# A change to a kernel

A Trainium2 kernel in raw Bass. Each change is traced through the code before it is run; then its result is given, and at the end why.

## The inputs

From the reference program:

~~~python
D_MODEL = 1024
BATCH = 1
SEQ = 512
DEPTH = 1
DEC_BATCH = 1
DEC_SEQ = 64
PAST_LEN = 512
CHUNK = 64
HEAD_DIM = 64
A_HEADS = 8
A_KV_HEADS = 2
A_GROUP = A_HEADS // A_KV_HEADS
WINDOW = 128
WIN_CHUNKS = WINDOW // CHUNK
B_HEADS = 4
D_FF = 2816
ROPE_THETA = 10000.0
RMS_EPS = 1e-6
Q_BLOCK = 128
A_Q_COLS = A_HEADS * HEAD_DIM
A_KV_COLS = A_KV_HEADS * HEAD_DIM
B_QK_COLS = 2 * B_HEADS * HEAD_DIM
B_V_COLS = B_HEADS * 2 * HEAD_DIM
IN_COLS = A_Q_COLS + 2 * A_KV_COLS + 2 * B_QK_COLS + B_V_COLS
MIX_WIDTH = A_Q_COLS + B_V_COLS
SCALE = HEAD_DIM ** -0.5
NEG = -1e30
kernel_name = "hybrid_swa_sink_diff_attn_macaron_step"
~~~

The reference program's inputs, by name, type and shape:

~~~text
x_prompt: float32 [1, 512, 1024]
x_sample: float32 [1, 64, 1024]
cache_a_k: float32 [1, 1, 128, 2, 64]
cache_a_v: float32 [1, 1, 128, 2, 64]
cache_b_k: float32 [1, 1, 512, 8, 64]
cache_b_v: float32 [1, 1, 512, 4, 128]
ffn1_norm: float32 [1, 1024]
ffn1_w_gate: float32 [1, 1024, 2816]
ffn1_w_up: float32 [1, 1024, 2816]
ffn1_w_down: float32 [1, 2816, 1024]
mix_norm: float32 [1, 1024]
w_in: float32 [1, 1024, 2304]
attn_sinks: float32 [1, 8]
lambda_q1: float32 [1, 64]
lambda_k1: float32 [1, 64]
lambda_q2: float32 [1, 64]
lambda_k2: float32 [1, 64]
subln_norm: float32 [1, 128]
w_out: float32 [1, 1024, 1024]
ffn2_norm: float32 [1, 1024]
ffn2_w_gate: float32 [1, 1024, 2816]
ffn2_w_up: float32 [1, 1024, 2816]
ffn2_w_down: float32 [1, 2816, 1024]
final_norm: float32 [1024]
~~~

## The kernel

This version passes the check below. Parts that the changes do not touch are left out, as marked.

~~~python
import concourse.bass as bass
import numpy as np
from concourse import mybir
from contextlib import ExitStack
FP32 = mybir.dt.float32
FP32R = mybir.dt.float32r
ALU = mybir.AluOpType
ACT = mybir.ActivationFunctionType
AX = mybir.AxisListType
P = 128
D_MODEL, D_FF = 1024, 2816
SEQ, DEC = 512, 64
TOK = SEQ + DEC
HALF = TOK // 2
CHUNK, HEAD = 64, 64
PAST, A_PAST = 512, 128
KD = D_MODEL // P
KF = D_FF // P
KF_HALF = KF // 2
PAIRS = 4
B_HEADS = 4
SEQ_TILES = SEQ // P
TOK_TILES = SEQ_TILES + 1
V_COLS = 640
V_HALF = V_COLS // 2
V_K = KD // 2
SLOT = KF_HALF * P
RAW_SLOTS, SPLIT_SLOTS = 4, 2
EPS = 1e-6
NEG = -1e30
SCALE = HEAD ** -0.5
LAM_INIT = 0.2
BANK = 512
TILES = ["ka", "qa0", "qa1", "qa2", "qa3"] + [f"{n}b{h}" for h in range(B_HEADS) for n in "kq"]
V_BLOCKS = 4
FILL_START, FILL_A, FILL_B, LEAD = 3, (2, 2, 2, 3), (3.2, 3.2, 3.2, 2), 3
FFN_BLOCKS = 2 * KF + 2 * KD
W_V = FFN_BLOCKS
W_TILES = W_V + V_BLOCKS
W_OUT = W_TILES + len(TILES)
W_FFN2 = W_OUT + KD
BLOCKS = W_FFN2 + FFN_BLOCKS
def block_width(w):
    if W_V <= w < W_TILES:
        return V_K * V_HALF
    for first in (0, W_FFN2):
        if first + 2 * KF <= w < first + FFN_BLOCKS:
            return KF_HALF * P
    return KD * P
# ... lines 50 to 55 left out
    events, done, owed, ended = [], [0], [0], [False]
    steps = (len(TILES) + 1) * KD - 1
    def step():
        heads = sum(e[0] == "L" for e in events)
        if done[0] >= min(steps, len(TILES) * KD + PAIRS + heads):
            return False
        events.append(("k", done[0] // KD, done[0] % KD))
        done[0] += 1
        return True
    def fill(n):
        owed[0] += n
        if events[-1][0] != "k" and ended[0]:
            ended[0] = False
            return
        while owed[0] >= 1 and step():
            owed[0] -= 1
            if done[0] % KD == 0:
                ended[0] = True
                break
    def score(n):
        kind, t, _ = units[n]
        last = TILES.index(f"qa{t}" if kind[0] == "A" else f"qb{t}")
        while done[0] < (last + 1) * KD + LEAD and step():
            owed[0] = max(owed[0] - 1, 0)
        events.append(("S", n))
# ... lines 81 to 91 left out
        for part in range(parts):
# ... lines 93 to 117 left out
UNITS, ROUNDS, EVENTS = make_schedule()
def leaves_after(n, part):
    kind, _, i = UNITS[n]
    return kind[1:] == "s" or (kind == "A" and i == 1 and part == 1) or (kind == "B" and i == SEQ_TILES - 1)
def hybrid_step(nc, a, o):
    stack = ExitStack()
    with stack:
        def sb(name, shape, dt=FP32, where=stack):
            return where.enter_context(nc.sbuf_tensor(name, shape, dt))
        def sem(name):
            return stack.enter_context(nc.semaphore(name))
        res = sb("res", [P, KD, TOK])
# ... lines 130 to 134 left out
        rrow = sb("rrow", [P, TOK])
        sq = sb("sq", [P, TOK])
        ssq = sb("ssq", [P, TOK])
        ones = sb("ones", [P, P])
        eps = sb("eps", [P, 1])
        gains = sb("gains", [P, 4, KD])
        with ExitStack() as ffn_mem:
            h_hi = sb("h_hi", [P, KF, TOK], FP32R, ffn_mem)
            h_lo = sb("h_lo", [P, KF, TOK], FP32R, ffn_mem)
            gate = sb("gate", [P, TOK], FP32, ffn_mem)
            up = sb("up", [P, TOK], FP32, ffn_mem)
        with ExitStack() as att_mem:
            def am(name, shape, dt=FP32):
                return sb(name, shape, dt, att_mem)
# ... lines 149 to 178 left out
        gsub = small[:, 20:21]
        lvec = small[:, 21:21 + 4 * HEAD].rearrange("p (n d) -> p n d", n=4)
        acc = stack.enter_context(nc.psum_tensor("acc", [P, 8, BANK], FP32))
        NORM_BANK = 4
        x_in = [sem(f"x_in{i}") for i in range(2)]
        gains_in = sem("gains_in")
        consts_in = sem("consts_in")
        cache_in = sem("cache_in")
# ... lines 187 to 189 left out
        block_used = sem("block_used")
        set_up = sem("set_up")
        ssq_zero = sem("ssq_zero")
        sq_ready = sem("sq_ready")
        ssq_added = sem("ssq_added")
        uhi_ready = sem("uhi_ready")
        u_ready = sem("u_ready")
        res_ready = sem("res_ready")
        sum_done = sem("sum_done")
        rms_done = sem("rms_done")
        r_ready = sem("r_ready")
        g_out = sem("g_out")
        silu_done = sem("silu_done")
        u_out = sem("u_out")
        h_full = sem("h_full")
        hhi_ready = sem("hhi_ready")
        h_ready = sem("h_ready")
# ... lines 207 to 232 left out
        mix_ready = sem("mix_ready")
        kv_stored = sem("kv_stored")
        k_stored = [sem(f"k_stored{h}") for h in range(B_HEADS)]
        y_ready = sem("y_ready")
        y_stored = sem("y_stored")
        block = stack.enter_context(nc.Block())
        def norms_u(phase):
            return KD * phase
        T_BANK, O_BANK = 6, 7
        V_BANK = [4, 5, 6, 7, 3]
        TOK_SUM_BANK = 2
        def tile_bank(b):
            return T_BANK if b == 1 else 0
        def tile_users(b):
            name = TILES[b]
            return [n for n, u in enumerate(UNITS) if u[0] != "L" and (
                name == "ka" and u[0][0] == "A" or name == f"qa{u[1]}" and u[0][0] == "A"
                or name[1] == "b" and int(name[2]) == u[1] and u[0][0] == "B")]
# ... lines 251 to 261 left out
        def wait_outputs_left(pe, n):
            if UNITS[n][0][0] == "A":
                pe.wait_ge(mix_ready, mix_count[n])
            else:
                pe.wait_ge(o_copied, copy_count[n])
        def mix_tile(n):
            return UNITS[n][1] + (PAIRS if UNITS[n][0] == "L" else 0)
        def pair(n):
            return 2 + 2 * (order_at[n] % 2)
        def wait_scores_banks(pe, n):
            if order_at[n] < 2:
                return
            former = bank_order[order_at[n] - 2]
            if UNITS[former][0] == "L":
                pe.wait_ge(mix_ready, mix_count[former])
            else:
                pe.wait_ge(exp_done, score_at[former] + 1)
        @block.sync
        def _(sp):
            def load_block(base, i, per, j, src, width, first=False):
                w = base + per * i + j
                slot = (base + j) % RAW_SLOTS
                if not first:
                    sp.wait_ge(split_ready, w - RAW_SLOTS + 1)
                sp.dma_start(raw[slot][:, 0:width], src).then_inc(raw_in[slot], 16)
            sp.dma_start(gains[:], a["gains"]).then_inc(gains_in, 16)
            sp.dma_start(res[:, 0:4, :], a["x"][:, 0:4, :]).then_inc(x_in[0], 16)
            for w in range(RAW_SLOTS):
                if w == 2:
                    sp.dma_start(res[:, 4:8, :], a["x"][:, 4:8, :]).then_inc(x_in[1], 16)
                load_block(w, 0, 0, 0, a["w1gu"][w // 2, :, w % 2, :], KD * P, first=True)
            def ffn_loads(base, gu, dn, first):
                with sp.Fori(first, KF // 2) as i:
                    for j in range(4):
                        load_block(base, i, 4, j, a[gu][2 * i + j // 2, :, j % 2, :], KD * P)
                with sp.Fori(0, KD // 2) as i:
                    for j in range(4):
                        load_block(base + 2 * KF, i, 4, j, a[dn][2 * i + j // 2, :, j % 2, :], KF_HALF * P)
# ... lines 300 to 334 left out
                    sp.dma_start(o["bk_p"][h], k_b[:, h % 2, :]).then_inc(k_stored[h], 16)
                    sp.dma_start(o["bk_s"], k_all_b[:, :, PAST:PAST + DEC]).then_inc(kv_stored, 16)
            ffn_loads(W_FFN2, "w2gu", "w2d", 0)
            for d in range(KD):
                sp.wait_ge(y_ready, d + 1)
                sp.dma_start(o["y"][:, d, :], res[:, d, :]).then_inc(y_stored, 16)
            sp.wait_ge(y_stored, 16 * KD)
            sp.wait_ge(kv_stored, KV_STORES)
            for h in range(B_HEADS):
                sp.wait_ge(k_stored[h], 16)
        @block.tensor
        def _(pe):
            def block_ready(w):
                pe.wait_ge(split_ready, w + 1)
            def feature_products(bank, slot, k_in_slot, hi, lo, k, first, last):
                col = k_in_slot * P
                for n, (w_part, x_part) in enumerate(((w_hi, hi), (w_hi, lo), (w_lo, hi))):
                    for t in range(2):
                        m = nc.tensor.matmul(acc[:, bank + t, 0:HALF], w_part[slot][:, col:col + P],
                                             x_part[:, k, t * HALF:(t + 1) * HALF],
                                             start=first and n == 0, stop=last and n == 2)
                return m
            def norm_sums(norm, bank):
                pe.wait_ge(ssq_added, KD * (norm + 1))
                for t in range(2):
                    m = nc.tensor.matmul(acc[:, bank + t, 0:HALF], ones[:], ssq[:, t * HALF:(t + 1) * HALF],
                                         start=True, stop=True)
                m.then_inc(sum_done, 1)
            def gate_up(base, i, ffn, peeled):
                for j in range(2):
                    for part in range(2):
                        q = 2 * j + part
                        block_ready(base + 4 * i + q)
                        bank = 2 * q
                        if not peeled or i > 0:
                            pe.wait_ge((g_out, u_out)[part], KF * ffn + 2 * i + j - 1)
                        elif ffn and j == 0:
                            pe.wait_ge(res_ready, 2 * KD - 1 + part)
                        elif j == 1 and part == 0:
                            pe.wait_ge(rms_done, NORMS_BEFORE[ffn] + 1)
                        for k in range(KD):
                            if peeled and q == 0:
                                pe.wait_ge(u_ready, norms_u(2 * ffn) + k + 1)
                            m = feature_products(bank, (base + q) % SPLIT_SLOTS, k, u_hi, u_lo, k,
                                                 k == 0, k == KD - 1)
                        m.then_inc(block_used, 1)
                        if peeled and q == 0:
                            norm_sums(2 * ffn, NORM_BANK)
            def ffn(base, ffn_no):
                gate_up(base, 0, ffn_no, True)
                with pe.Fori(1, KF // 2) as i:
                    gate_up(base, i, ffn_no, False)
                down = base + 2 * KF
                def down_pair(i, peeled):
                    for j in range(2):
                        if not peeled:
                            pe.wait_ge(res_ready, DOWNS_BEFORE[ffn_no] + 2 * i + j - 1)
                        for c in range(2):
                            q = 2 * j + c
                            block_ready(down + 4 * i + q)
                            for kk in range(KF_HALF):
                                k = c * KF_HALF + kk
                                if peeled and j == 0:
                                    pe.wait_ge(h_ready, KF * ffn_no + k + 1)
                                m = feature_products(2 * j, (down + q) % SPLIT_SLOTS, kk, h_hi, h_lo, k,
                                                     k == 0, k == KF - 1)
                            m.then_inc(block_used, 1)
                pe.wait_ge(u_out, KF * ffn_no + KF - 1)
                down_pair(0, True)
                with pe.Fori(1, KD // 2) as i:
                    down_pair(i, False)
            pe.wait_ge(set_up, 2)
            ffn(0, 0)
            for c in range(2):
                for kc in range(2):
                    w = W_V + 2 * c + kc
# ... lines 411 to 530 left out
            def heads_back(n):
                h = UNITS[n][1]
                wait_scores_banks(pe, n)
                pe.wait_ge(ob_ready, h + 1)
                bank = pair(n)
                for tt in range(SEQ_TILES):
                    nc.tensor.transpose(acc[:, bank, tt * P:(tt + 1) * P], o_b[:, h % 2, tt, :], ident[:])
                nc.tensor.transpose(acc[:, bank + 1, 0:DEC], o_b[0:DEC, h % 2, SEQ_TILES, :],
                                    ident[0:DEC, 0:DEC]).then_inc(ob_turned, 1)
            def out_step(d, k):
                bank = 2 * (d % 2)
                if k == 0:
                    block_ready(W_OUT + d)
                    if d >= 2:
                        pe.wait_ge(res_ready, KD + d - 1)
                    elif d == 0:
                        pe.wait_ge(x_out, len(TILES))
                    else:
                        pe.wait_ge(exp_done, len(score_order))
                        pe.wait_ge(mix_ready, mix_count[bank_order[-1]])
                if d == 0:
                    pe.wait_ge(mix_ready, max(c for n, c in mix_count.items() if mix_tile(n) == k))
                m = feature_products(bank, (W_OUT + d) % SPLIT_SLOTS, k, mix_hi, mix_lo, k, k == 0, k == KD - 1)
                if k == KD - 1:
                    m.then_inc(block_used, 1)
# ... lines 556 to 581 left out
                for k in range(KD):
                    out_step(d, k)
            ffn(W_FFN2, 1)
            norm_sums(3, NORM_BANK)
        @block.scalar
        def _(act):
            def hi_part(w, width, w_static):
                act.wait_ge(raw_in[w_static % RAW_SLOTS], 16 * arrivals(w, w_static))
                if w_static >= SPLIT_SLOTS:
                    act.wait_ge(block_used, w - SPLIT_SLOTS + 1)
                nc.scalar.activation(w_hi[w_static % SPLIT_SLOTS][:, 0:width],
                                     raw[w_static % RAW_SLOTS][:, 0:width], ACT.Copy).then_inc(hi_ready, 1)
            def arrivals(w, w_static):
                if isinstance(w, int):
                    return w // RAW_SLOTS + 1
                return w_static // RAW_SLOTS + 1 + w.iteration
            class Later:
                def __init__(self, first, i):
                    self.first, self.iteration = first, i
                def __sub__(self, n):
                    return self.first - n + 4 * self.iteration
            def square(d):
                act.wait_ge(ssq_added, square.before + d)
                nc.scalar.activation(sq[:], res[:, d, :], ACT.Square).then_inc(sq_ready, 1)
            def rms(count, bank):
                act.wait_ge(sum_done, count + 1)
                nc.scalar.activation(rrow[:, :].rearrange("p (t n) -> p t n", t=2), acc[:, bank:bank + 2, 0:HALF],
                                     ACT.Sqrt, scale=1.0 / D_MODEL, bias=eps[:, 0:1]).then_inc(rms_done, 1)
            def u_hi_part(norm, d):
                nc.scalar.activation(u_hi[:, d, :], res[:, d, :], ACT.Copy,
                                     scale=gains[:, norm, d:d + 1]).then_inc(uhi_ready, 1)
            def static_wait():
                act.wait_ge(gains_in, 16)
            act.wait_ge(gains_in, 16)
            act.wait_ge(set_up, 2)
            for d in range(KD):
                act.wait_ge(x_in[d // 4], 16)
                u_hi_part(0, d)
                if d == 0:
                    hi_part(0, block_width(0), 0)
                square.before = 0
                square(d)
                if d == 0:
                    hi_part(1, block_width(1), 1)
            def gate_up(base, i, ffn_no, last=False):
                for j in range(2):
                    for part in range(2):
                        q = 2 * j + part
                        w_static = base + q + 2
                        w = Later(w_static, i) if not isinstance(i, int) else w_static + 4 * i
                        width = block_width(w) if isinstance(w, int) else KD * P
                        hi_part(w, width, w_static)
                        if part == 0:
                            if isinstance(i, int) and i == 0 and j == 0:
                                rms(NORMS_BEFORE[ffn_no], NORM_BANK)
                            act.wait_ge(g_out, KF * ffn_no + 2 * i + j + 1)
                            nc.scalar.activation(gate[:], gate[:], ACT.Silu).then_inc(silu_done, 1)
                        else:
                            act.wait_ge(h_full, KF * ffn_no + 2 * i + j + 1)
                            static_wait()
                            nc.scalar.activation(h_hi[:, 2 * i + j, :], up[:], ACT.Copy).then_inc(hhi_ready, 1)
            def residual_next(norm, d, count):
                act.wait_ge(res_ready, count + d + 1)
                act.wait_ge(ssq_added, KD * norm + d)
                static_wait()
                if norm < 3:
                    nc.scalar.activation(u_hi[:, d, :], res[:, d, :], ACT.Copy,
                                         scale=gains[:, norm, bass.ds(d, 1)]).then_inc(uhi_ready, 1)
                nc.scalar.activation(sq[:], res[:, d, :], ACT.Square).then_inc(sq_ready, 1)
            def ffn(base, ffn_no):
                gate_up(base, 0, ffn_no)
                with act.Fori(1, KF // 2 - 1) as i:
                    gate_up(base, i, ffn_no)
                gate_up(base, KF // 2 - 1, ffn_no)
                down = base + 2 * KF
                def down_pair(i):
                    for j in range(2):
                        for c in range(2):
                            w_static = down + 2 * j + c + 2
                            w = Later(w_static, i) if not isinstance(i, int) else w_static + 4 * i
                            if not isinstance(w, int) or w < BLOCKS:
                                hi_part(w, block_width(w) if isinstance(w, int) else SLOT, w_static)
                        residual_next(2 * ffn_no + 1, 2 * i + j, DOWNS_BEFORE[ffn_no])
                with act.Fori(0, KD // 2 - 1) as i:
                    down_pair(i)
                down_pair(KD // 2 - 1)
# ... lines 668 to 753 left out
            def root(n):
                h = UNITS[n][1]
                act.wait_ge(ss_ready, h + 1)
                nc.scalar.activation(ss_o[:, 1, h % 2, 0:TOK_TILES], ss_o[:, 0, h % 2, 0:TOK_TILES], ACT.Sqrt,
                                     scale=1.0 / P, bias=eps[:, 0:1]).then_inc(ss_root, 1)
            def mix_hi_b(n):
                h = UNITS[n][1]
                act.wait_ge(ob_turned, h + 1)
                act.wait_ge(coef_ready, 1)
                bank = pair(n)
                nc.scalar.activation(mix_hi[:, PAIRS + h, 0:SEQ], acc[:, bank, :], ACT.Copy, scale=lam[:, 6:7])
                nc.scalar.activation(mix_hi[:, PAIRS + h, SEQ:TOK], acc[:, bank + 1, 0:DEC], ACT.Copy,
                                     scale=lam[:, 6:7]).then_inc(mixhi_ready, 1)
# ... lines 767 to 782 left out
                hi_part(w + 2, block_width(w + 2), w + 2)
                residual_next(2, d, KD)
            ffn(W_FFN2, 1)
            rms(NORMS_BEFORE[1] + 1, NORM_BANK)
        @block.vector
        def _(dve):
            chain = [0]
            def then(ins):
                chain[0] += 1
                ins.then_inc(dv, 1)
                dve.wait_ge(dv, chain[0])
            def lo_part(w, width, w_static):
                dve.wait_ge(hi_ready, w + 1)
                nc.vector.tensor_tensor(w_lo[w_static % SPLIT_SLOTS][:, 0:width], raw[w_static % RAW_SLOTS][:, 0:width],
                                        w_hi[w_static % SPLIT_SLOTS][:, 0:width].bitcast(FP32),
                                        ALU.subtract).then_inc(split_ready, 1)
            def u_lo_part(norm, d):
                nc.vector.scalar_tensor_tensor(out=u_lo[:, d, :], in0=res[:, d, :], scalar=gains[:, norm, bass.ds(d, 1)],
                                               in1=u_hi[:, d, :].bitcast(FP32), op0=ALU.mult,
                                               op1=ALU.subtract).then_inc(u_ready, 1)
# ... lines 803 to 805 left out
            for d in range(KD):
                dve.wait_ge(uhi_ready, d + 1)
                u_lo_part(0, d)
                if d < 2:
                    lo_part(d, block_width(d), d)
            def halves(t):
                return t.rearrange("p (t n) -> p t n", t=2)
            def gate_up(base, i, ffn_no):
                for j in range(2):
                    f = 2 * i + j
                    for part in range(2):
                        q = 2 * j + part
                        w = base + 4 * i + q + 2
                        lo_part(w, block_width(w) if isinstance(w, int) else KD * P, base + q + 2)
                        bank = 2 * q
                        dve.wait_ge(block_used, w - 1)
                        if part == 0:
                            if isinstance(i, int) and i == 0 and j == 0:
                                dve.wait_ge(rms_done, NORMS_BEFORE[ffn_no] + 1)
                                nc.vector.reciprocal(rrow[:], rrow[:]).then_inc(r_ready, 1)
                                dve.wait_ge(r_ready, NORMS_BEFORE[ffn_no] + 1)
                            nc.vector.tensor_tensor(halves(gate[:, :]), acc[:, bank:bank + 2, 0:HALF], halves(rrow[:, :]),
                                                    ALU.mult).then_inc(g_out, 1)
                        else:
                            nc.vector.tensor_tensor(halves(up[:, :]), acc[:, bank:bank + 2, 0:HALF], halves(rrow[:, :]),
                                                    ALU.mult).then_inc(u_out, 1)
                            dve.wait_ge(u_out, KF * ffn_no + f + 1)
                            dve.wait_ge(silu_done, KF * ffn_no + f + 1)
                            nc.vector.tensor_tensor(up[:], up[:], gate[:], ALU.mult).then_inc(h_full, 1)
                            dve.wait_ge(h_full, KF * ffn_no + f + 1)
                            dve.wait_ge(hhi_ready, KF * ffn_no + f + 1)
                            nc.vector.tensor_tensor(h_lo[:, f, :], up[:], h_hi[:, f, :].bitcast(FP32),
                                                    ALU.subtract).then_inc(h_ready, 1)
            def next_u(norm, d):
                dve.wait_ge(uhi_ready, norms_u(norm) + d + 1)
                u_lo_part(norm, d)
            def ffn(base, ffn_no):
                gate_up(base, 0, ffn_no)
                with dve.Fori(1, KF // 2 - 1) as i:
                    gate_up(base, i, ffn_no)
                gate_up(base, KF // 2 - 1, ffn_no)
                down = base + 2 * KF
                def down_pair(i):
                    for j in range(2):
                        d = 2 * i + j
                        for c in range(2):
                            w = down + 4 * i + 2 * j + c + 2
                            if not isinstance(w, int) or w < BLOCKS:
                                lo_part(w, block_width(w) if isinstance(w, int) else SLOT, down + 2 * j + c + 2)
                        dve.wait_ge(block_used, down + 4 * i + 2 * j + 2)
                        nc.vector.scalar_tensor_tensor(out=halves(res[:, d, :]), in0=acc[:, 2 * j:2 * j + 2, 0:HALF],
                                                       scalar=0.5, in1=halves(res[:, d, :]), op0=ALU.mult,
                                                       op1=ALU.add).then_inc(res_ready, 1)
                        if ffn_no == 0:
                            next_u(1, d)
                with dve.Fori(0, KD // 2 - 1) as i:
                    down_pair(i)
                down_pair(KD // 2 - 1)
# ... lines 864 to 984 left out
            def head_squares(n):
                t = UNITS[n][1]
                dve.wait_ge(o_squared, 2 * t + 2)
                nc.vector.tensor_reduce(ss_o[:, 0, t % 2, 0:TOK_TILES], sq_o[:], AX.X,
                                        ALU.add).then_inc(ss_ready, 1)
            def head_norm(n):
                h = UNITS[n][1]
                head_squares(n)
                dve.wait_ge(ss_root, h + 1)
                then(nc.vector.reciprocal(ss_o[:, 2, h % 2, 0:TOK_TILES], ss_o[:, 1, h % 2, 0:TOK_TILES]))
                for tt in range(TOK_TILES):
                    m = nc.vector.tensor_scalar(o_b[:, h % 2, tt, :], o_b[:, h % 2, tt, :],
                                                ss_o[:, 2, h % 2, tt:tt + 1], None, ALU.mult)
                m.then_inc(ob_ready, 1)
            def heads_back(n):
                h = UNITS[n][1]
                bank = pair(n)
                dve.wait_ge(mixhi_ready, h + 1)
                nc.vector.scalar_tensor_tensor(out=mix_lo[:, PAIRS + h, 0:SEQ], in0=acc[:, bank, :], scalar=lam[:, 6:7],
                                               in1=mix_hi[:, PAIRS + h, 0:SEQ].bitcast(FP32), op0=ALU.mult,
                                               op1=ALU.subtract)
                nc.vector.scalar_tensor_tensor(out=mix_lo[:, PAIRS + h, SEQ:TOK], in0=acc[:, bank + 1, 0:DEC],
                                               scalar=lam[:, 6:7], in1=mix_hi[:, PAIRS + h, SEQ:TOK].bitcast(FP32),
                                               op0=ALU.mult, op1=ALU.subtract).then_inc(mix_ready, 1)
# ... lines 1009 to 1033 left out
            for h in range(B_HEADS):
                dve.wait_ge(k_stored[h], 16)
            ffn(W_FFN2, 1)
            dve.wait_ge(rms_done, NORMS_BEFORE[1] + 2)
            nc.vector.reciprocal(rrow[:], rrow[:]).then_inc(r_ready, 1)
            dve.wait_ge(r_ready, NORMS_BEFORE[1] + 2)
            for d in range(KD):
                nc.vector.scalar_tensor_tensor(out=res[:, d, :], in0=res[:, d, :], scalar=gains[:, 3, d:d + 1],
                                               in1=rrow[:], op0=ALU.mult, op1=ALU.mult).then_inc(y_ready, 1)
        @block.gpsimd
        def _(gp):
            steps = [0]
            def then(ins):
                steps[0] += 1
                ins.then_inc(gp_step, 1)
                gp.wait_ge(gp_step, steps[0])
            def sums(norm, times, loop=False):
                if norm:
                    gp.wait_ge(sum_done, SUMS_BEFORE[norm])
                nc.gpsimd.memset(ssq[:], 0.0).then_inc(ssq_zero, 1)
                gp.wait_ge(ssq_zero, norm + 1)
                with gp.Fori(0, KD) as d:
                    gp.wait_ge(sq_ready, KD * norm + d + 1)
                    gp.wait_ge(ssq_added, KD * norm + d)
                    nc.gpsimd.tensor_tensor(ssq[:], ssq[:], sq[:], ALU.add).then_inc(ssq_added, 1)
            sums(0, KD)
            sums(1, KD)
            gp.wait_ge(block_used, FFN_BLOCKS)
            nc.gpsimd.memset(q_diag[:], 0.0).then_inc(zeroed, 1)
            gp.wait_ge(r_ready, 3)
            gp.wait_ge(consts_in, 48)
            for c in range(2):
                nc.gpsimd.tensor_tensor(trig_r[:, c, :], trig[:, c, :], rrow[:], ALU.mult).then_inc(trig_ready, 1)
            gp.wait_ge(trig_ready, 2)
            gp.wait_ge(zeroed, 1)
            for b, name in enumerate(TILES):
# ... lines 1070 to 1100 left out
                                then(m)
                m.then_inc(rope_done, 1)
                gp.wait_ge(rope_done, b + 1)
            sums(2, KD)
            sums(3, KD)
KV_STORES = 16 * 8
NORMS_BEFORE = (0, 3)
SUMS_BEFORE = (0, 1, 3, 4)
DOWNS_BEFORE = (0, 2 * KD)
last_round = {u: r for r, (u, _) in enumerate(ROUNDS)}
units_bs = [n for n, u in enumerate(UNITS) if u[0] == "Bs"]
HEAD_ORDER = np.concatenate([np.arange(0, 16), np.arange(32, 48), np.arange(16, 32), np.arange(48, 64)])
def kernel(**inputs):
# ... lines 1114 to 1117 left out
    def tiled(w, cols):
        k, n = w.shape
        return w.reshape(k // P, P, n // cols, cols).transpose(2, 1, 0, 3).reshape(n // cols, P, -1)
    def gate_up(g, u):
        return np.stack([tiled(g, P), tiled(u, P)], axis=2)
    def down(w):
        t = tiled(w, P).reshape(KD, P, 2, -1)
        return t
    def per_partition(v):
        return v.reshape(-1, P).T
# ... lines 1128 to 1132 left out
    def head_cols(w, heads):
        return np.concatenate([w[:, h * HEAD + HEAD_ORDER] for h in heads], axis=1)
# ... lines 1135 to 1143 left out
    def keys(c, heads):
        c = c[:, :, HEAD_ORDER]
        return c.transpose(1, 2, 0).reshape(heads // 2, P, -1)
# ... lines 1147 to 1149 left out
    dims = np.tile(HEAD_ORDER, 2)
# ... lines 1151 to 1154 left out
    sink_s = np.concatenate([np.tile(sinks[0:4], (HEAD, 1)), np.tile(sinks[4:8], (HEAD, 1))], axis=0)
    lam = np.concatenate([x[n][0] for n in ("lambda_q1", "lambda_k1", "lambda_q2", "lambda_k2")])[None]
    small = np.concatenate([np.tile(sink_p, (P, 1)), sink_s, x["subln_norm"][0][:, None], np.tile(lam, (P, 1))], axis=1)
    gains = np.stack([per_partition(x[n].reshape(-1)) for n in ("ffn1_norm", "mix_norm", "ffn2_norm", "final_norm")],
                     axis=1)
# ... lines 1160 to 1176 left out
    a = {k: nc.dram_tensor(f"in_{k}", v.shape, mybir.dt.from_np(v.dtype), kind="ExternalInput").ap()
         for k, v in arrays.items()}
    o = {k: nc.dram_tensor(f"out_{k}", s, FP32, kind="ExternalOutput").ap() for k, s in outs.items()}
# ... lines 1180 to 1183 left out
    def keys_back(k, heads):
        return k.reshape(heads, HEAD, -1)[:, back].transpose(2, 0, 1)
# ... lines 1186 to 1195 left out
~~~

## The check

Each version is built for the chip and then run in the instruction-level simulator with its race detector on. The run must end, and the outputs must be finite and agree with the reference within bounds. A version can fail by a data race, a semaphore race, a deadlock, NaN or inf, wrong values, a read of memory that it has not written, or a refusal by the build. The simulator fills memory that was never written with NaN and refuses most reads of bytes that still belong to an earlier tile.

## Change 1, to the kernel above

~~~diff
--- before.py
+++ after.py
@@ -40,6 +40,8 @@
 W_OUT = W_TILES + len(TILES)
 W_FFN2 = W_OUT + KD
 BLOCKS = W_FFN2 + FFN_BLOCKS
+WARM_UP = 12
+Y_GP = 2
 def block_width(w):
     if W_V <= w < W_TILES:
         return V_K * V_HALF
@@ -179,8 +181,8 @@
         gsub = small[:, 20:21]
         lvec = small[:, 21:21 + 4 * HEAD].rearrange("p (n d) -> p n d", n=4)
         acc = stack.enter_context(nc.psum_tensor("acc", [P, 8, BANK], FP32))
-        NORM_BANK = 4
-        x_in = [sem(f"x_in{i}") for i in range(2)]
+        NORM_BANK, FINAL_BANK = 6, 4
+        x_in = [sem(f"x_in{i}") for i in range(KD // 2)]
         gains_in = sem("gains_in")
         consts_in = sem("consts_in")
         cache_in = sem("cache_in")
@@ -233,7 +235,12 @@
         mix_ready = sem("mix_ready")
         kv_stored = sem("kv_stored")
         k_stored = [sem(f"k_stored{h}") for h in range(B_HEADS)]
+        last_half = sem("last_half")
+        last_sq = sem("last_sq")
+        y_scaled = sem("y_scaled")
+        final_r = sem("final_r")
         y_ready = sem("y_ready")
+        y_gp = sem("y_gp")
         y_stored = sem("y_stored")
         block = stack.enter_context(nc.Block())
         def norms_u(phase):
@@ -285,10 +292,8 @@
                     sp.wait_ge(split_ready, w - RAW_SLOTS + 1)
                 sp.dma_start(raw[slot][:, 0:width], src).then_inc(raw_in[slot], 16)
             sp.dma_start(gains[:], a["gains"]).then_inc(gains_in, 16)
-            sp.dma_start(res[:, 0:4, :], a["x"][:, 0:4, :]).then_inc(x_in[0], 16)
             for w in range(RAW_SLOTS):
-                if w == 2:
-                    sp.dma_start(res[:, 4:8, :], a["x"][:, 4:8, :]).then_inc(x_in[1], 16)
+                sp.dma_start(res[:, 2 * w:2 * w + 2, :], a["x"][:, 2 * w:2 * w + 2, :]).then_inc(x_in[w], 16)
                 load_block(w, 0, 0, 0, a["w1gu"][w // 2, :, w % 2, :], KD * P, first=True)
             def ffn_loads(base, gu, dn, first):
                 with sp.Fori(first, KF // 2) as i:
@@ -335,10 +340,14 @@
                     sp.dma_start(o["bk_p"][h], k_b[:, h % 2, :]).then_inc(k_stored[h], 16)
                     sp.dma_start(o["bk_s"], k_all_b[:, :, PAST:PAST + DEC]).then_inc(kv_stored, 16)
             ffn_loads(W_FFN2, "w2gu", "w2d", 0)
-            for d in range(KD):
-                sp.wait_ge(y_ready, d + 1)
-                sp.dma_start(o["y"][:, d, :], res[:, d, :]).then_inc(y_stored, 16)
-            sp.wait_ge(y_stored, 16 * KD)
+            for t in range(2):
+                tok = slice(t * HALF, (t + 1) * HALF)
+                sp.wait_ge(y_gp, Y_GP * (t + 1))
+                sp.dma_start(o["y"][:, 0:Y_GP, tok], res[:, 0:Y_GP, tok]).then_inc(y_stored, 16)
+                for d in range(Y_GP, KD, 2):
+                    sp.wait_ge(y_ready, (KD - Y_GP) * t + d - Y_GP + 2)
+                    sp.dma_start(o["y"][:, d:d + 2, tok], res[:, d:d + 2, tok]).then_inc(y_stored, 16)
+            sp.wait_ge(y_stored, 16 * 2 * (1 + (KD - Y_GP) // 2))
             sp.wait_ge(kv_stored, KV_STORES)
             for h in range(B_HEADS):
                 sp.wait_ge(k_stored[h], 16)
@@ -346,10 +355,10 @@
         def _(pe):
             def block_ready(w):
                 pe.wait_ge(split_ready, w + 1)
-            def feature_products(bank, slot, k_in_slot, hi, lo, k, first, last):
+            def feature_products(bank, slot, k_in_slot, hi, lo, k, first, last, token_halves=(0, 1)):
                 col = k_in_slot * P
                 for n, (w_part, x_part) in enumerate(((w_hi, hi), (w_hi, lo), (w_lo, hi))):
-                    for t in range(2):
+                    for t in token_halves:
                         m = nc.tensor.matmul(acc[:, bank + t, 0:HALF], w_part[slot][:, col:col + P],
                                              x_part[:, k, t * HALF:(t + 1) * HALF],
                                              start=first and n == 0, stop=last and n == 2)
@@ -370,16 +379,16 @@
                             pe.wait_ge((g_out, u_out)[part], KF * ffn + 2 * i + j - 1)
                         elif ffn and j == 0:
                             pe.wait_ge(res_ready, 2 * KD - 1 + part)
-                        elif j == 1 and part == 0:
+                        elif q == 3:
                             pe.wait_ge(rms_done, NORMS_BEFORE[ffn] + 1)
                         for k in range(KD):
                             if peeled and q == 0:
                                 pe.wait_ge(u_ready, norms_u(2 * ffn) + k + 1)
+                            if peeled and q == 2 and k == 2:
+                                norm_sums(2 * ffn, NORM_BANK)
                             m = feature_products(bank, (base + q) % SPLIT_SLOTS, k, u_hi, u_lo, k,
                                                  k == 0, k == KD - 1)
                         m.then_inc(block_used, 1)
-                        if peeled and q == 0:
-                            norm_sums(2 * ffn, NORM_BANK)
             def ffn(base, ffn_no):
                 gate_up(base, 0, ffn_no, True)
                 with pe.Fori(1, KF // 2) as i:
@@ -401,9 +410,43 @@
                             m.then_inc(block_used, 1)
                 pe.wait_ge(u_out, KF * ffn_no + KF - 1)
                 down_pair(0, True)
-                with pe.Fori(1, KD // 2) as i:
+                with pe.Fori(1, KD // 2 - ffn_no) as i:
                     down_pair(i, False)
+            def last_down_pair():
+                down = BLOCKS - 4
+                done = DOWNS_BEFORE[1] + KD - 2
+                for q in range(4):
+                    if q < 3:
+                        block_ready(down + q)
+                    if q == 0:
+                        pe.wait_ge(res_ready, done - 1)
+                    if q < 2:
+                        for kk in range(KF_HALF):
+                            k = q * KF_HALF + kk
+                            m = feature_products(0, (down + q) % SPLIT_SLOTS, kk, h_hi, h_lo, k, k == 0, k == KF - 1)
+                        m.then_inc(block_used, 1)
+                pe.wait_ge(res_ready, done)
+                for t in range(2):
+                    for c in range(2):
+                        block_ready(down + 2 + c)
+                        for kk in range(KF_HALF):
+                            k = c * KF_HALF + kk
+                            if t == 1 and k == 4:
+                                final_sums(0)
+                            m = feature_products(2, (down + c) % SPLIT_SLOTS, kk, h_hi, h_lo, k, k == 0, k == KF - 1, (t,))
+                    m.then_inc(last_half, 1)
+                final_sums(1)
+            def final_sums(t):
+                bank = FINAL_BANK + t
+                tok = slice(t * HALF, (t + 1) * HALF)
+                if t == 0:
+                    pe.wait_ge(ssq_added, KD * 4 - 1)
+                nc.tensor.matmul(acc[:, bank, 0:HALF], ones[:], ssq[:, tok], start=True, stop=False)
+                pe.wait_ge(last_sq, t + 1)
+                nc.tensor.matmul(acc[:, bank, 0:HALF], ones[:], sq[:, tok], start=False, stop=True).then_inc(sum_done, 1)
             pe.wait_ge(set_up, 2)
+            for _ in range(WARM_UP):
+                nc.tensor.matmul(acc[:, NORM_BANK, 0:P], ones[:], ones[:], start=True, stop=True)
             ffn(0, 0)
             for c in range(2):
                 for kc in range(2):
@@ -582,7 +625,7 @@
                 for k in range(KD):
                     out_step(d, k)
             ffn(W_FFN2, 1)
-            norm_sums(3, NORM_BANK)
+            last_down_pair()
         @block.scalar
         def _(act):
             def hi_part(w, width, w_static):
@@ -601,8 +644,9 @@
                 def __sub__(self, n):
                     return self.first - n + 4 * self.iteration
             def square(d):
-                act.wait_ge(ssq_added, square.before + d)
-                nc.scalar.activation(sq[:], res[:, d, :], ACT.Square).then_inc(sq_ready, 1)
+                if d >= 2:
+                    act.wait_ge(ssq_added, d - 1)
+                nc.scalar.activation((sq, up)[d % 2][:], res[:, d, :], ACT.Square).then_inc(sq_ready, 1)
             def rms(count, bank):
                 act.wait_ge(sum_done, count + 1)
                 nc.scalar.activation(rrow[:, :].rearrange("p (t n) -> p t n", t=2), acc[:, bank:bank + 2, 0:HALF],
@@ -614,16 +658,30 @@
                 act.wait_ge(gains_in, 16)
             act.wait_ge(gains_in, 16)
             act.wait_ge(set_up, 2)
+            nc.scalar.activation(rrow[:, 0:1], eps[:], ACT.Copy)
             for d in range(KD):
-                act.wait_ge(x_in[d // 4], 16)
+                act.wait_ge(x_in[d // 2], 16)
                 u_hi_part(0, d)
-                if d == 0:
-                    hi_part(0, block_width(0), 0)
-                square.before = 0
+                if d % 3 == 0 and d < 6:
+                    hi_part(d // 3, block_width(d // 3), d // 3)
+            for d in range(KD // 2):
                 square(d)
-                if d == 0:
-                    hi_part(1, block_width(1), 1)
-            def gate_up(base, i, ffn_no, last=False):
+            def hidden(ffn_no, f):
+                act.wait_ge(g_out, KF * ffn_no + f + 1)
+                nc.scalar.activation(gate[:], gate[:], ACT.Silu).then_inc(silu_done, 1)
+                act.wait_ge(h_full, KF * ffn_no + f + 1)
+                nc.scalar.activation(h_hi[:, f, :], up[:], ACT.Copy).then_inc(hhi_ready, 1)
+            def first_gate_up(base, ffn_no):
+                for w in range(base + 2, base + 6):
+                    hi_part(w, block_width(w), w)
+                    if w == 2:
+                        for d in range(KD // 2, KD):
+                            square(d)
+                    if w == base + 3:
+                        rms(NORMS_BEFORE[ffn_no], NORM_BANK)
+                    if w >= base + 4:
+                        hidden(ffn_no, w - base - 4)
+            def gate_up(base, i, ffn_no):
                 for j in range(2):
                     for part in range(2):
                         q = 2 * j + part
@@ -632,8 +690,6 @@
                         width = block_width(w) if isinstance(w, int) else KD * P
                         hi_part(w, width, w_static)
                         if part == 0:
-                            if isinstance(i, int) and i == 0 and j == 0:
-                                rms(NORMS_BEFORE[ffn_no], NORM_BANK)
                             act.wait_ge(g_out, KF * ffn_no + 2 * i + j + 1)
                             nc.scalar.activation(gate[:], gate[:], ACT.Silu).then_inc(silu_done, 1)
                         else:
@@ -649,7 +705,7 @@
                                          scale=gains[:, norm, bass.ds(d, 1)]).then_inc(uhi_ready, 1)
                 nc.scalar.activation(sq[:], res[:, d, :], ACT.Square).then_inc(sq_ready, 1)
             def ffn(base, ffn_no):
-                gate_up(base, 0, ffn_no)
+                first_gate_up(base, ffn_no)
                 with act.Fori(1, KF // 2 - 1) as i:
                     gate_up(base, i, ffn_no)
                 gate_up(base, KF // 2 - 1, ffn_no)
@@ -661,7 +717,8 @@
                             w = Later(w_static, i) if not isinstance(i, int) else w_static + 4 * i
                             if not isinstance(w, int) or w < BLOCKS:
                                 hi_part(w, block_width(w) if isinstance(w, int) else SLOT, w_static)
-                        residual_next(2 * ffn_no + 1, 2 * i + j, DOWNS_BEFORE[ffn_no])
+                        if ffn_no == 0 or not isinstance(i, int) or j == 0:
+                            residual_next(2 * ffn_no + 1, 2 * i + j, DOWNS_BEFORE[ffn_no])
                 with act.Fori(0, KD // 2 - 1) as i:
                     down_pair(i)
                 down_pair(KD // 2 - 1)
@@ -783,7 +840,18 @@
                 hi_part(w + 2, block_width(w + 2), w + 2)
                 residual_next(2, d, KD)
             ffn(W_FFN2, 1)
-            rms(NORMS_BEFORE[1] + 1, NORM_BANK)
+            for d in range(Y_GP):
+                nc.scalar.activation((gate, up)[d][:], res[:, d, :], ACT.Copy,
+                                     scale=gains[:, 3, d:d + 1]).then_inc(y_scaled, 1)
+            for t in range(2):
+                tok = slice(t * HALF, (t + 1) * HALF)
+                act.wait_ge(res_ready, DOWNS_BEFORE[1] + KD + t)
+                if t == 0:
+                    act.wait_ge(ssq_added, 4 * KD - 1)
+                nc.scalar.activation(sq[:, tok], res[:, KD - 1, tok], ACT.Square).then_inc(last_sq, 1)
+                act.wait_ge(sum_done, SUMS_BEFORE[3] + 2 + t)
+                nc.scalar.activation(rrow[:, tok], acc[:, FINAL_BANK + t, 0:HALF], ACT.Sqrt, scale=1.0 / D_MODEL,
+                                     bias=eps[:, 0:1]).then_inc(rms_done, 1)
         @block.vector
         def _(dve):
             chain = [0]
@@ -806,41 +874,57 @@
             for d in range(KD):
                 dve.wait_ge(uhi_ready, d + 1)
                 u_lo_part(0, d)
-                if d < 2:
-                    lo_part(d, block_width(d), d)
+                if d % 3 == 0 and d < 6:
+                    lo_part(d // 3, block_width(d // 3), d // 3)
             def halves(t):
                 return t.rearrange("p (t n) -> p t n", t=2)
+            def gate_out(base, blocks, j):
+                dve.wait_ge(block_used, base + blocks + 1)
+                nc.vector.tensor_tensor(halves(gate[:, :]), acc[:, 4 * j:4 * j + 2, 0:HALF], halves(rrow[:, :]),
+                                        ALU.mult).then_inc(g_out, 1)
+            def up_out(base, blocks, j):
+                dve.wait_ge(block_used, base + blocks + 2)
+                nc.vector.tensor_tensor(halves(up[:, :]), acc[:, 4 * j + 2:4 * j + 4, 0:HALF], halves(rrow[:, :]),
+                                        ALU.mult).then_inc(u_out, 1)
+            def hidden(ffn_no, f):
+                dve.wait_ge(u_out, KF * ffn_no + f + 1)
+                dve.wait_ge(silu_done, KF * ffn_no + f + 1)
+                nc.vector.tensor_tensor(up[:], up[:], gate[:], ALU.mult).then_inc(h_full, 1)
+                dve.wait_ge(h_full, KF * ffn_no + f + 1)
+                dve.wait_ge(hhi_ready, KF * ffn_no + f + 1)
+                nc.vector.tensor_tensor(h_lo[:, f, :], up[:], h_hi[:, f, :].bitcast(FP32),
+                                        ALU.subtract).then_inc(h_ready, 1)
+            def first_gate_up(base, ffn_no):
+                for w in (base + 2, base + 3):
+                    lo_part(w, block_width(w), w)
+                dve.wait_ge(rms_done, NORMS_BEFORE[ffn_no] + 1)
+                nc.vector.reciprocal(rrow[:], rrow[:]).then_inc(r_ready, 1)
+                dve.wait_ge(r_ready, NORMS_BEFORE[ffn_no] + 1)
+                for f in range(2):
+                    if f == 1:
+                        lo_part(base + 5, block_width(base + 5), base + 5)
+                    gate_out(base, 2 * f, f)
+                    if f == 1:
+                        dve.wait_ge(h_ready, KF * ffn_no + 1)
+                    up_out(base, 2 * f, f)
+                    if f == 0:
+                        lo_part(base + 4, block_width(base + 4), base + 4)
+                    hidden(ffn_no, f)
             def gate_up(base, i, ffn_no):
                 for j in range(2):
                     f = 2 * i + j
-                    for part in range(2):
-                        q = 2 * j + part
-                        w = base + 4 * i + q + 2
-                        lo_part(w, block_width(w) if isinstance(w, int) else KD * P, base + q + 2)
-                        bank = 2 * q
-                        dve.wait_ge(block_used, w - 1)
-                        if part == 0:
-                            if isinstance(i, int) and i == 0 and j == 0:
-                                dve.wait_ge(rms_done, NORMS_BEFORE[ffn_no] + 1)
-                                nc.vector.reciprocal(rrow[:], rrow[:]).then_inc(r_ready, 1)
-                                dve.wait_ge(r_ready, NORMS_BEFORE[ffn_no] + 1)
-                            nc.vector.tensor_tensor(halves(gate[:, :]), acc[:, bank:bank + 2, 0:HALF], halves(rrow[:, :]),
-                                                    ALU.mult).then_inc(g_out, 1)
-                        else:
-                            nc.vector.tensor_tensor(halves(up[:, :]), acc[:, bank:bank + 2, 0:HALF], halves(rrow[:, :]),
-                                                    ALU.mult).then_inc(u_out, 1)
-                            dve.wait_ge(u_out, KF * ffn_no + f + 1)
-                            dve.wait_ge(silu_done, KF * ffn_no + f + 1)
-                            nc.vector.tensor_tensor(up[:], up[:], gate[:], ALU.mult).then_inc(h_full, 1)
-                            dve.wait_ge(h_full, KF * ffn_no + f + 1)
-                            dve.wait_ge(hhi_ready, KF * ffn_no + f + 1)
-                            nc.vector.tensor_tensor(h_lo[:, f, :], up[:], h_hi[:, f, :].bitcast(FP32),
-                                                    ALU.subtract).then_inc(h_ready, 1)
+                    w = base + 4 * i + 2 * j + 2
+                    w_static = base + 2 * j + 2
+                    lo_part(w, block_width(w) if isinstance(w, int) else KD * P, w_static)
+                    gate_out(base, 4 * i + 2 * j, j)
+                    lo_part(w + 1, block_width(w + 1) if isinstance(w, int) else KD * P, w_static + 1)
+                    up_out(base, 4 * i + 2 * j, j)
+                    hidden(ffn_no, f)
             def next_u(norm, d):
                 dve.wait_ge(uhi_ready, norms_u(norm) + d + 1)
                 u_lo_part(norm, d)
             def ffn(base, ffn_no):
-                gate_up(base, 0, ffn_no)
+                first_gate_up(base, ffn_no)
                 with dve.Fori(1, KF // 2 - 1) as i:
                     gate_up(base, i, ffn_no)
                 gate_up(base, KF // 2 - 1, ffn_no)
@@ -852,6 +936,8 @@
                             w = down + 4 * i + 2 * j + c + 2
                             if not isinstance(w, int) or w < BLOCKS:
                                 lo_part(w, block_width(w) if isinstance(w, int) else SLOT, down + 2 * j + c + 2)
+                        if ffn_no and isinstance(i, int) and j == 1:
+                            break
                         dve.wait_ge(block_used, down + 4 * i + 2 * j + 2)
                         nc.vector.scalar_tensor_tensor(out=halves(res[:, d, :]), in0=acc[:, 2 * j:2 * j + 2, 0:HALF],
                                                        scalar=0.5, in1=halves(res[:, d, :]), op0=ALU.mult,
@@ -1034,12 +1120,19 @@
             for h in range(B_HEADS):
                 dve.wait_ge(k_stored[h], 16)
             ffn(W_FFN2, 1)
-            dve.wait_ge(rms_done, NORMS_BEFORE[1] + 2)
-            nc.vector.reciprocal(rrow[:], rrow[:]).then_inc(r_ready, 1)
-            dve.wait_ge(r_ready, NORMS_BEFORE[1] + 2)
-            for d in range(KD):
-                nc.vector.scalar_tensor_tensor(out=res[:, d, :], in0=res[:, d, :], scalar=gains[:, 3, d:d + 1],
-                                               in1=rrow[:], op0=ALU.mult, op1=ALU.mult).then_inc(y_ready, 1)
+            for t in range(2):
+                tok = slice(t * HALF, (t + 1) * HALF)
+                dve.wait_ge(last_half, t + 1)
+                nc.vector.scalar_tensor_tensor(out=res[:, KD - 1, tok], in0=acc[:, 2 + t, 0:HALF], scalar=0.5,
+                                               in1=res[:, KD - 1, tok], op0=ALU.mult, op1=ALU.add).then_inc(res_ready, 1)
+                dve.wait_ge(rms_done, NORMS_BEFORE[1] + 2 + t)
+                nc.vector.reciprocal(rrow[:, tok], rrow[:, tok]).then_inc(final_r, 1)
+                dve.wait_ge(final_r, t + 1)
+                dve.wait_ge(res_ready, DOWNS_BEFORE[1] + KD + t)
+                for d in range(Y_GP, KD):
+                    nc.vector.scalar_tensor_tensor(out=res[:, d, tok], in0=res[:, d, tok],
+                                                   scalar=gains[:, 3, d:d + 1], in1=rrow[:, tok], op0=ALU.mult,
+                                                   op1=ALU.mult).then_inc(y_ready, 1)
         @block.gpsimd
         def _(gp):
             steps = [0]
@@ -1047,17 +1140,23 @@
                 steps[0] += 1
                 ins.then_inc(gp_step, 1)
                 gp.wait_ge(gp_step, steps[0])
-            def sums(norm, times, loop=False):
-                if norm:
-                    gp.wait_ge(sum_done, SUMS_BEFORE[norm])
+            def clear_sums(norm):
                 nc.gpsimd.memset(ssq[:], 0.0).then_inc(ssq_zero, 1)
                 gp.wait_ge(ssq_zero, norm + 1)
-                with gp.Fori(0, KD) as d:
+            def sums(norm):
+                gp.wait_ge(sum_done, SUMS_BEFORE[norm])
+                clear_sums(norm)
+                with gp.Fori(0, KD - 1 if norm == 3 else KD) as d:
                     gp.wait_ge(sq_ready, KD * norm + d + 1)
                     gp.wait_ge(ssq_added, KD * norm + d)
                     nc.gpsimd.tensor_tensor(ssq[:], ssq[:], sq[:], ALU.add).then_inc(ssq_added, 1)
-            sums(0, KD)
-            sums(1, KD)
+            clear_sums(0)
+            with gp.Fori(0, KD // 2) as i:
+                for j in range(2):
+                    gp.wait_ge(sq_ready, 2 * i + j + 1)
+                    gp.wait_ge(ssq_added, 2 * i + j)
+                    nc.gpsimd.tensor_tensor(ssq[:], ssq[:], (sq, up)[j][:], ALU.add).then_inc(ssq_added, 1)
+            sums(1)
             gp.wait_ge(block_used, FFN_BLOCKS)
             nc.gpsimd.memset(q_diag[:], 0.0).then_inc(zeroed, 1)
             gp.wait_ge(r_ready, 3)
@@ -1101,8 +1200,15 @@
                                 then(m)
                 m.then_inc(rope_done, 1)
                 gp.wait_ge(rope_done, b + 1)
-            sums(2, KD)
-            sums(3, KD)
+            sums(2)
+            sums(3)
+            gp.wait_ge(y_scaled, Y_GP)
+            for part in range(2):
+                gp.wait_ge(final_r, part + 1)
+                tok = slice(part * HALF, (part + 1) * HALF)
+                for d in range(Y_GP):
+                    nc.gpsimd.tensor_tensor(res[:, d, tok], (gate, up)[d][:, tok], rrow[:, tok],
+                                            ALU.mult).then_inc(y_gp, 1)
 KV_STORES = 16 * 8
 NORMS_BEFORE = (0, 3)
 SUMS_BEFORE = (0, 1, 3, 4)
~~~

### Trace

1. Hunks in order.
- Constants `WARM_UP = 12`, `Y_GP = 2`.
- `NORM_BANK, FINAL_BANK = 6, 4`; four `x_in` semaphores.
- New semaphores `last_half`, `last_sq`, `y_scaled`, `final_r`, `y_gp`.
- SP: x arrives as four pairs of features; y leaves by token half.
- PE: `token_halves` argument; `norm_sums` moves to q == 2, k == 2; the `rms_done` wait moves to q == 3; the loop of the second FFN's down part is one trip shorter; `last_down_pair` and `final_sums` are new; warm-up matmuls go into bank 6.
- ACT: squares alternate between `sq` and `up`; a one-column write to `rrow`; `first_gate_up`; the tail works by halves.
- DVE: `gate_out`, `up_out`, `hidden`, `first_gate_up`; `break` in the last down pair; the tail by halves.
- GpSimd: `clear_sums`, alternating `(sq, up)` reads, 7 trips for norm 3, two y features.

2. Loading x. SP sends `res[:, 2*w:2*w+2]` with `x_in[w]`. ACT waits `x_in[d // 2]` at 16 before feature d: d = 0 uses 0, d = 3 uses 1, d = 7 uses 3. Each semaphore has one DMA, so 16 means all its data landed. DVE reads `res` after `uhi_ready`, which follows that wait. Closed.

3. Warm-up. `ones[:]` is [128, 128] fp32, used after `pe.wait_ge(set_up, 2)`. The output is bank 6, columns 0 to 127, one bank. The next writer is PE too, and the Trainium skill's TensorE page has matmuls complete in program order. The added `rrow[:, 0:1]` write reads `eps` after `set_up`; `rms` overwrites it only after its `sum_done` wait, which follows ACT's later squares through `ssq_added` and `sq_ready`; DVE reads `rrow` only after `rms_done`.

4. Can the alternating squares overwrite a buffer still being read? `square(d)` waits `ssq_added >= d - 1`. d = 2 needs 1, so the add of feature 0 from `sq` is complete. d = 3 needs 2, so `up` has been read. d = 7 needs 6, which covers feature 5. GpSimd waits `sq_ready >= 2*i + j + 1` and takes `(sq, up)[j]`: i = 0, j = 1 takes feature 1 from `up`; i = 3, j = 1 takes feature 7. The first DVE write to `up` follows `rms_done`, which follows `sum_done`, which follows `ssq_added >= 8`. Ordered.

5. First gate/up, base 0. ACT does blocks 0 and 1 at d = 0 and 3, DVE in the same order. PE q = 0 needs `u_ready` 1 to 8 and split 1, giving `block_used` 1. ACT `hi_part(2)` needs `block_used >= 1`; squares 4 to 7 follow; `hi_part(3)` needs 2, supplied by q = 1. PE q = 2 reaches k = 2 and waits `ssq_added >= 8`, which those squares supply. Its sums go to banks 6 and 7 while q = 2 accumulates in 4 and 5. ACT `rms` waits `sum_done >= 1`. PE q = 3 waits `rms_done >= 1` before reusing banks 6 and 7. No cycle.

6. DVE side: `lo_part(2)`, `lo_part(3)`, reciprocal, `gate_out` at `block_used >= 1`, `up_out` at 2, `lo_part(4)`, `hidden(0)`. ACT runs `hi_part(4)` (needs 3) before `hidden(0)`, so DVE's `hi_ready >= 5` is met. `hi_part(5)` needs 4, after q = 3. For f = 1, `gate_out(base, 2, 1)` reads bank 4 at 3 blocks and `up_out` bank 6 at 4 blocks; `h_ready >= 1` and `hhi_ready >= 1` protect `up`. Middle trip i = 5, j = 1: `gate_out` waits base + 23 and `up_out` base + 24, equal to the former `w - 1`. Closed.

7. Second FFN, banks 4 to 7. q = 2 has lost its direct `rms_done` wait, but banks 4 and 5 no longer hold the norm sums. PE has waited `res_ready >= 16` and every `u_ready` of norm 2, placing it after DVE's output additions and ACT's `u_hi` copies in `residual_next(2, ...)`. The sums in 6 and 7 wait `ssq_added >= 24`, which is after the ACT squares there too. No conflict appears in printed lines.

8. Last down pair. The PE loop covers i = 1, 2 and leaves d = 6, 7. `down = BLOCKS - 4`, `done = 22`. Bank 0 is reused at `res_ready >= 21` (d = 4 is the 21st), banks 2 and 3 at 22 (d = 5). Blocks down + 2 and down + 3 need `block_used` BLOCKS - 3 and BLOCKS - 2, both supplied by q = 0 and 1. DVE adds d = 6 at BLOCKS - 2, then breaks at j = 1. ACT squares d = 6, so `sq_ready` reaches 31; GpSimd's 7 trips bring `ssq_added` to 31, equal to `4 * KD - 1`. Closed.

9. What is `sum_done` at the tail? Old `rms(count, ...)` waits `count + 1`. `NORMS_BEFORE[1] = 3`, so the norm-2 root waits 4, and the old final root, `rms(NORMS_BEFORE[1] + 1, ...)`, waited 5. GpSimd clears `ssq` for norm 3 after `sum_done >= SUMS_BEFORE[3] = 4`, the only thing holding that memset behind PE's read in `norm_sums(2)`. A total above 4 after norm 2 would leave that memset unordered in the passing version. Some attention increments are in omitted lines, but these printed waits pin the total to 4. The diff adds none before the tail; warm-up matmuls carry no increment.

10. Tail by hand, t = 0. PE finishes half 0, `last_half` = 1. DVE adds that half, `res_ready` = 24. ACT passes `DOWNS_BEFORE[1] + KD + 0 = 24` and `ssq_added >= 31`, squares the half, `last_sq` = 1. PE `final_sums(0)` at t == 1, k == 4 issues two matmuls into bank 4; the second carries `then_inc(sum_done, 1)`: `sum_done` = 5. ACT now executes `act.wait_ge(sum_done, SUMS_BEFORE[3] + 2 + t)`, which is 4 + 2 + 0 = 6.

11. Can anything supply the sixth increment? Only `final_sums(1)`, behind `pe.wait_ge(last_sq, 2)`. The second `last_sq` comes from ACT's t = 1 square, after the blocked wait in ACT's queue. PE waits for ACT and ACT for PE. DVE, having done half 0, sits at `rms_done >= 5`; GpSimd at `final_r >= 1`; SP at `y_gp >= 2`. None increments `sum_done`.

12. Remaining tail operands: GpSimd's y products use SBUF only, and bank 4 was last read by DVE before its `h_ready`. The x, square and bank moves all close on printed waits. The finding is the threshold of 6 where 5 is the count, certain on every schedule. The forecast is a hang in the final norm, with ACT and PE waiting on each other.

Verdict before the run: it deadlocks (chance of passing: 4 in 100).

### Result

The version deadlocked.

~~~text
DeadlockException: Deadlock detected!
simulate(): machine quiescent with 17 timeline(s) still parked — deadlock:
  Core 0: ACT waits for PE, PE waits for ACT.
  The program has branches, so an instruction said to be still to come may never run.
  Core 0: ACT is stuck at I-5469 (Activation, kernel.py:853): sum_done (Sem121) is 5 and must be >= 6. PE I-4551 (Matmult, kernel.py:446) would add 1, but PE is stuck 
~~~

## Trying a fix

Steps 9 to 11 found it: the message's `sum_done` 5 comes from `final_sums(0)`, and the required 6 is ACT's `SUMS_BEFORE[3] + 2 + t` at t = 0. The message is cut after PE "is stuck". The threshold must be 5, then 6.

~~~diff
--- before.py
+++ after.py
@@ -850,5 +850,5 @@
                     act.wait_ge(ssq_added, 4 * KD - 1)
                 nc.scalar.activation(sq[:, tok], res[:, KD - 1, tok], ACT.Square).then_inc(last_sq, 1)
-                act.wait_ge(sum_done, SUMS_BEFORE[3] + 2 + t)
+                act.wait_ge(sum_done, SUMS_BEFORE[3] + 1 + t)
                 nc.scalar.activation(rrow[:, tok], acc[:, FINAL_BANK + t, 0:HALF], ACT.Sqrt, scale=1.0 / D_MODEL,
                                      bias=eps[:, 0:1]).then_inc(rms_done, 1)
~~~

ACT now waits for 5 and 6, which `final_sums(0)` and `final_sums(1)` supply, so each root follows its own sum and no earlier one. `rms_done` then reaches 5 and 6, as DVE expects. The tail after this wait has never run: a race on the halves of `sq`, `rrow` or `res` could appear, but the printed waits order them, and the y counts add up to 128. The remaining risk is mostly in left-out lines. Chance of passing: 90 in 100.

The patched version passed the check.

The pass confirms that 5 and 6 are the right counts and that the tail behind this wait runs without a race or wrong values in the simulator; the patched version was not run on a chip. The patch cures the fault: each root waits for the sum of its own half, no order is added beyond that, and the whole change is kept. No other printed wait needs the same correction. The left-out lines remain unread.

## Why change 1 failed

The rule: a cumulative wait must be reachable through increments that do not depend on work queued behind that wait. Before the change, `rms(NORMS_BEFORE[1] + 1, ...)` waited for `count + 1`, which the single increment of `norm_sums(3, NORM_BANK)` met, and that increment needed no work that ACT issues behind the wait.

A chip would hang too (not run). The skill's page on debugging hangs lists an unsatisfiable set of semaphore waits as a cause, and this one does not depend on timing.

The trace in hindsight. The forecast of the trace was right. Steps 9 to 11 decided it and hold. Rechecked numbers that hold: 21 and 22 for the bank reuse in the last down pair, 31 squares added, `res_ready` 24 for the first half, and `rms_done` 5 for DVE. Step 9 inferred the total before the tail from printed waits because some attention increments are left out; the count in the message settles that. Step 3 takes `eps` and `ones` as covered by `set_up`, whose increments are in left-out lines; the patched version's pass supports this in the simulator.

To carry over. When a final reduction is split into halves that feed each other across two engines, recount every cumulative threshold from the total before the split: each wait must be met by increments that need no work queued behind it on the waiting engine. Here ACT issues the square of half t + 1 behind the wait for half t, so half t's own increment must meet that wait.
